# A change to a kernel

A Trainium2 kernel in raw Bass. Each change is traced through the code before it is run; then its result is given, and at the end why.

## The inputs

From the reference program:

~~~python
D_MODEL = 1024
BATCH = 1
SEQ = 512
DEPTH = 1
MEM_LEN = 256
MIX_WIDTH = D_MODEL
GDN_HEADS = 4
GDN_HEAD_DIM = 128
GDN_WIDTH = GDN_HEADS * GDN_HEAD_DIM
CFM_WIDTH = MIX_WIDTH - GDN_WIDTH
GDN_SHORT_CONV = 4
CHUNK = 64
CFM_KERNEL = 31
XATTN_HEADS = 4
XATTN_HEAD_DIM = D_MODEL // XATTN_HEADS
D_FF = 2816
FFN_CONV = 3
EPS = 1e-6
IN_COLS = 4 * GDN_WIDTH + 2 * GDN_HEADS + 2 * CFM_WIDTH
DEPTH_2 = 2
N_A_LAYERS = DEPTH_2 // 2
N_B_LAYERS = DEPTH_2 - N_A_LAYERS
RET_HEADS = 4
RET_QK_DIM = 256
RET_V_DIM = 512
RET_WIDTH = RET_HEADS * RET_V_DIM
RET_QK_WIDTH = RET_HEADS * RET_QK_DIM
RET_CHUNK = 128
ROPE_BASE = 10000.0
SB_HEADS = 8
SB_QK_DIM = 128
SB_V_DIM = 256
SB_QK_WIDTH = SB_HEADS * SB_QK_DIM
SB_WIDTH = SB_HEADS * SB_V_DIM
SB_BLOCK = 128
_drawn_inputs = setup_inputs
def setup_inputs(seed=0):
    out = dict(first_inputs(seed))
    for name, value in second_inputs(seed + 1).items():
        if name != "x":
            out[name + "_2"] = value
    return out
def setup_inputs(seed=0):
    import zlib
    import numpy as np
    out = dict(_drawn_inputs(seed))
    spreads = {}
    factors = {'cfm_ln_b': 3.114,
     'ffn_conv_b': 2.749,
     'ret_norm_post_2': 5.823,
     'kv_norm_2': 6.609,
     'sb_norm_pre_2': 6.175,
     'sb_norm_post_2': 6.991}
    for name, (base, spread) in spreads.items():
        noise = np.random.default_rng([zlib.crc32(name.encode()), seed]).standard_normal(out[name].shape)
        drawn = base * np.exp(spread * noise) if base else spread * noise
        out[name] = __import__('jax').numpy.asarray(drawn.astype(out[name].dtype))
    for name, factor in factors.items():
        out[name] = (out[name] * factor).astype(out[name].dtype)
    return out
~~~

## The kernel

This version passes the check below. Parts that the changes do not touch are left out, as marked.

~~~python
from contextlib import ExitStack
import numpy as np
import concourse.bass as bass
from concourse import mybir
F32 = mybir.dt.float32
F32R = mybir.dt.float32r
ALU = mybir.AluOpType
ACT = mybir.ActivationFunctionType
AXX = mybir.AxisListType.X
T = 512
NB = 4
EPS = 1e-6
NRAW = 3
NSPL = 4
SLAB = 1024
# ... lines 16 to 24 left out
CSH = ["id64", "mc", "ms", "e1", "e2", "e4", "e8", "e16", "e32"]
# ... lines 26 to 38 left out
    def wait_ge(self, sem, value):
        if self.had.get(sem.name, 0) < value:
            self.had[sem.name] = value
            self.e.wait_ge(sem, value)
# ... lines 43 to 45 left out
    def wait_ge(self, *a, **k):
        return self
    def then_inc(self, *a, **k):
        return self
# ... lines 50 to 54 left out
        self.both = first, last
# ... lines 56 to 76 left out
def bc(ap, n):
    return ap.unsqueeze(2).broadcast_to([ap.shape[0], ap.shape[1], n])
def bm(ap, n):
    return ap.unsqueeze(1).broadcast_to([ap.shape[0], n, ap.shape[1]])
# ... lines 81 to 108 left out
        o += g + v if p == 3 else v + g
    o += [("sout", 12 + i) for i in range(4)]
    return o
def program(nc, A, out):
    root = ExitStack()
    with root:
        def sem(n):
            return root.enter_context(nc.semaphore(n))
        def alloc(stack, name, shape, dt=F32):
            return stack.enter_context(nc.sbuf_tensor(name, shape, dt))
        def under(name, shape, dt):
            with ExitStack() as ph:
                return alloc(ph, name, shape, dt)
        PS = [root.enter_context(nc.psum_tensor(f"ps{i}", [128, 512], F32)) for i in range(8)]
        RAW = [alloc(root, f"raw{i}", [128, SLAB]) for i in range(NRAW)]
        SH = [alloc(root, f"sh{i}", [128, SLAB], F32R) for i in range(NSPL)]
        SL = [alloc(root, f"sl{i}", [128, SLAB], F32R) for i in range(NSPL)]
        XH = alloc(root, "xh", [128, 8, T], F32R)
        XL = alloc(root, "xl", [128, 8, T], F32R)
        X2HU = alloc(root, "x2hu", [128, 4, T], F32R)
        X2LU = alloc(root, "x2lu", [128, 4, T], F32R)
        PRM = alloc(root, "prm", [128, NPRM])
        IDN = alloc(root, "idn", [128, 128])
        ONE = alloc(root, "one", [128, 128])
        RB = alloc(root, "rb", [128, T])
        RC = alloc(root, "rc", [128, 16])
        MSQ = alloc(root, "msq", [128, 16])
        NH = alloc(root, "nh", [128, 16])
        EPB = alloc(root, "epb", [128, 1])
        SPLIT = under("split", [128, 1280], F32R)
        SQ = [alloc(root, f"sq{i}", [128, T]) for i in range(2)]
        DG = alloc(root, "dg", [128, T])
        SA = DG
        VH = under("vh", [128, 4, T], F32R)
        QK0 = alloc(root, "qk0", [128, 4, T])
        ACC = alloc(root, "acc", [128, 4, T])
        KQL = under("kql", [128, 4, T], F32R)
        KM = alloc(root, "km", [128, 8, 256])
        KQ = KM[:].rearrange("p (a b) m -> p a (b m)", b=2)
        VM = QK0[:].rearrange("p a t -> p (a t)").rearrange("p (b c) -> p b c", b=2)
        with ExitStack() as ph:
# ... lines 150 to 154 left out
            CH = alloc(ph, "ch", [128, len(CSH), 64])
# ... lines 156 to 175 left out
        X2H = Halves(alloc(root, "x2hd", [128, 4, T], F32R), X2HU)
        X2L = Halves(alloc(root, "x2ld", [128, 4, T], F32R), X2LU)
        H = alloc(root, "h", [128, 8, T])
        Y = alloc(root, "y", [128, 8, T])
# ... lines 180 to 185 left out
        with ExitStack() as ph:
            UP = [alloc(ph, f"up{i}", [128, T + 4]) for i in range(4)]
            UC = [alloc(ph, f"uc{i}", [128, T]) for i in range(4)]
# ... lines 189 to 214 left out
        QKS = (QK0, QK1)
# ... lines 216 to 223 left out
        QR, KR = KQ[:, 0:2, :], KQ[:, 2:4, :]
# ... lines 225 to 229 left out
        csh = {n: CH[:, i, :] for i, n in enumerate(CSH)}
# ... lines 231 to 252 left out
        def g3(x):
            return x.rearrange("p (g c) -> p g c", c=64)
        def v4(x):
            return x[:].rearrange("p (h b c) -> p h b c", h=2, b=NB)
        RR = (slice(0, 64), slice(64, 128))
        CHUNKS = [(h, tb, par) for h in range(2) for tb in range(NB) for par in range(2)]
        R1, R2, R3, R4 = ([XW[i][:], UW[i][:]] for i in range(4))
        UAW = [UN[p][0] for p in range(2)]
        UA = [UAW[p][:, 64:576] for p in range(2)]
        UL = [UN[p][1][:] for p in range(2)]
        UTF = KM[:, 2:6, :].rearrange("p a m -> p (a m)").rearrange("p (g c) -> p g c", c=128)
        UTT = [KM[:, 0:2, :].rearrange("p a m -> p (a m)"), UN[1][2][:]]
        UT, UX = ([R2[p][:, i * 512:i * 512 + 512] for p in range(2)] for i in range(2))
        UZ = [(UTT[p], UX[p]) for p in range(2)]
        KBANK = ((4, 5), (2, 3))
        WQ = [x[:].rearrange("p (g y c) -> p g y c", y=4, c=64) for x in (XWQ, UWQ)]
        def smp(p, i, n=8):
            return SMP[p][:, 8 * i:8 * i + n]
        def hb(x):
            return x.rearrange("p (h b) -> p h b", b=NB)
        def by_head(i, p):
            return sv3(i)[:, :, 2 * p:2 * p + 2].rearrange("p b h -> p h b")
        MSQK, RQK, NK, FJ, FK = 0, 2, 4, 5, 6
        LEVELS = (1, 2, 4, 8, 16, 32)
        def sig(n, step=1):
            return Sig(sem(n), step)
        d_prm, d_prs, d_cst, d_wab, d_mem, d_cm, d_ch, d_cs, d_dd, d_sb = (
            sig("d_" + n, 16) for n in ("prm", "prs", "cst", "wab", "mem", "cm", "ch", "cs", "dd", "sb"))
        d_x = [sig(f"d_x{i}", 16) for i in range(8)]
# ... lines 282 to 295 left out
        gmm, gdv, gac, ggp = (sig(n) for n in ("gdn_ps", "gdn_vec", "gdn_act", "gdn_pool"))
# ... lines 297 to 307 left out
        signals = [d_prm, d_prs, xsum, d_cst, d_wab, d_mem, d_cm, d_ch, d_cs, d_dd, d_sb, *d_x, *d_h, *d_w, *d_a, hi, lo, used, xh, xl,
                   x2h, x2l, sq, sa, cs, ms, pw, dg, rw, rb, hs, zero, hvp, yr, out_ps, hva, cv, cva, wabh, wabl, lgt, lgp, dcv, dca, vtp, vts,
                   gmm, gdv, gac, ggp, memh, meml, memq, mems, glv, gla, tpd, tpa, tpp, kmv, vma, gtv, gta, lnv, lna, lnp,
                   lnq, onv, onp, onq, ya, yv, hv, axm, axv, axa, ffv, ffa, rtv, rta, rtm, rtg, stv, sta, stm]
        order = weight_order()
        at = {key: j for j, key in enumerate(order)}
# ... lines 314 to 334 left out
        def wait_x(q, src, k, hf=1):
            h_, l_ = (x2h, x2l) if src[0] == "2" else (memh, meml) if src == "m" else (xh, xl)
            key = (src, k, hf) if src in ("b1", "b2", "b3", "b4", "2b4") else (src, k)
# ... lines 338 to 370 left out
        def tensor_program(e):
# ... lines 372 to 374 left out
            def bank(i):
                for s, key in rel[i]:
                    pe.wait_ge(*s[key])
                return PS[i]
            def views(j, c):
                return [x[j % NSPL][:].rearrange("p (k c) -> p k c", c=c) for x in (SH, SL)]
            def three(dst, wh, wl, ah, al, start, stop):
                e.matmul(dst, wh, ah, start=start, stop=False, skip_group_check=True)
                e.matmul(dst, wl, ah, start=False, stop=False, skip_group_check=True)
                return e.matmul(dst, wh, al, start=False, stop=stop, skip_group_check=True)
            def one(dst, a, b, start, stop):
                return e.matmul(dst, a, b, start=start, stop=stop, skip_group_check=True)
# ... lines 387 to 390 left out
            def slab(j, X, src, nk=8, N=T, mt=1, beats=2, at_bank=None):
                dst = [bank(i) for i in at_bank]
# ... lines 393 to 395 left out
                for m in range(mt):
                    c = slice(m * 128, m * 128 + 128)
                    for k in range(nk):
                        wait_x(pe, src, k)
                        t = three(dst[m][:, 0:N], wh[:, k, c], wl[:, k, c], X[0][:, k, 0:N], X[1][:, k, 0:N], k == 0,
# ... lines 401 to 406 left out
            def group(j0, moving, banks, nk=8, mt=1, ks=None, pre=None, post=None, lag=(0, 0, 1)):
                dst = [[PS[i] for i in b] for b in banks]
# ... lines 409 to 436 left out
            def tokens(j0, X, src, banks, nb=NB, beats=2):
                dst = [PS[i] for i in banks]
# ... lines 439 to 516 left out
            def decay():
# ... lines 518 to 522 left out
                one(b[:, 16:32], BLK, sv(1), False, True).then_inc(*gmm("cum"))
# ... lines 524 to 527 left out
                e.transpose(b[0:16, 0:128], sv(3), IDN[:]).then_inc(*gmm("g16"))
                rel[6] = [(dcv, "g16")]
                yield
                for p in range(2):
                    for h in range(2):
                        b = bank(6 + h)
                        pe.wait_ge(*dcv["g16"])
                        for tb in range(NB):
                            q = tb * 4 + 2 * p + h
                            t = one(b[:, tb * 128:tb * 128 + 128], IDN[0:16, q:q + 1].broadcast_to([16, 128]),
                                    G16, True, True)
                        t.then_inc(*gmm(("grow", p, h)))
# ... lines 540 to 542 left out
            def chain(p):
                QK = QKS[p]
                A_, B_ = KBANK[p]
                yield
                b = bank(B_)
                for h, tb, par in CHUNKS:
                    c = slice(tb * 128 + par * 64, tb * 128 + par * 64 + 64)
                    o = (h * 4 + tb) * 64
                    pe.wait_ge(*cva[4 + 2 * p + h])
                    t = one(b[RR[par], o:o + 64], QK[:, 2 + h, c], QK[:, 2 + h, c], True, True)
                t.then_inc(*gmm((p, "kk")))
                rel[B_] = [(gdv, (p, "lt"))]
# ... lines 555 to 557 left out
                for h in range(2):
                    b = bank(A_)
# ... lines 560 to 563 left out
                    rel[A_] = [(vts, (p, h))]
                    yield
                b = bank(B_)
                for h, tb, par in CHUNKS:
                    c = slice(tb * 128 + par * 64, tb * 128 + par * 64 + 64)
                    o = (h * 4 + tb) * 64
                    t = one(b[RR[par], o:o + 64], QK[:, 2 + h, c], QK[:, h, c], True, True)
                t.then_inc(*gmm((p, "qk")))
                rel[B_] = [(gdv, (p, "at"))]
                b = bank(A_)
                pe.wait_ge(*gdv[(p, "d1t")])
                for h, tb, par in CHUNKS:
                    o = (h * 4 + tb) * 64
                    R = RR[par]
                    t = one(b[R, o:o + 64], UL[p][R, o:o + 64], csh["id64"][R, :], True, True)
                t.then_inc(*gmm((p, "d", 0)))
                rel[A_] = [(gac, (p, "d", 0))]
# ... lines 581 to 603 stand in the diff
                    for tb in range(NB):
                        c = slice(tb * 128, tb * 128 + 128)
                        t = e.transpose(b[:, c], QK[:, 2 + h, c], IDN[:])
                    t.then_inc(*gmm((p, "keys", h)))
                    rel[KBANK[p][h]] = [(gdv, (p, "keys", h))]
                yield
                for h in range(2):
                    b = bank(KBANK[p][h])
                    pe.wait_ge(*gdv[(p, "tt")])
                    pe.wait_ge(*vts[(p, h)])
                    pe.wait_ge(*zero["utf"])
                    for tb in range(NB):
                        c = slice(tb * 128, tb * 128 + 128)
                        t = one(b[:, c], UTF[:, h * 4 + tb, :], hd(R1[p], h)[:, c], True, True)
                    t.then_inc(*gmm((p, "u", h)))
                    rel[KBANK[p][h]] = [(gac, (p, "u", h))]
                yield
                for h in range(2):
                    b = bank(KBANK[p][h])
                    pe.wait_ge(*gdv[(p, "keys", h)])
                    for tb in range(NB):
                        c = slice(tb * 128, tb * 128 + 128)
                        t = one(b[:, c], hd(R2[p], h)[:, c], UTF[:, h * 4 + tb, :], True, True)
                    t.then_inc(*gmm((p, "w", h)))
                    rel[KBANK[p][h]] = [(gac, (p, "w", h))]
# ... lines 629 to 632 left out
                for n in range(8):
                    tb, par = n // 2, n % 2
                    b = bank(6 + par)
                    pe.wait_ge(*gac[(p, "wq", 1)])
# ... lines 637 to 640 left out
                    t.then_inc(*gmm((p, "ws", n)))
                    yield
                    pe.wait_ge(*gdv[(p, "vn", n)])
                    if n < 7:
                        a = bank(A_)
                        for h in range(2):
                            t = one(a[:, h * 128:h * 128 + 128], hd(R4[p], h)[:, tb * 128:tb * 128 + 128],
                                    VNZ[par][:, h, :], True, True)
                        t.then_inc(*gmm((p, "kv", n)))
                        rel[A_] = [(gdv, (p, "s", n))]
                    pe.wait_ge(*gdv[(p, "at")])
                    for h in range(2):
                        o = (h * 4 + tb + par) * 64
                        t = one(b[:, h * 128:h * 128 + 128], UAW[p][:, o:o + 128], VNZ[par][:, h, :], False, True)
                    t.then_inc(*gmm((p, "o", n)))
                    rel[6 + par] = [(gac, (p, "tok", n))]
                    yield
                for h in range(2):
                    b = bank(6 + h)
                    pe.wait_ge(*gac[(p, "tok", 7)])
                    for tb in range(NB):
                        t = e.transpose(b[:, tb * 128:tb * 128 + 128], QK[:, h, tb * 128:tb * 128 + 128], IDN[:])
                    t.then_inc(*gmm((p, "otr", h)))
                yield
                rel[6], rel[7] = [(gac, (p, "ot", 0))], [(gac, (p, "ot", 1))]
# ... lines 666 to 762 left out
            def last_four(b, j, X_, src, nk=8, mt=1):
                for hf in range(2):
                    c = TH[hf]
                    for m in range(4, 8):
                        dst = bank(y_bank(m, hf))[:, 0:256]
# ... lines 768 to 1094 left out
        def scalar_program(e):
# ... lines 1096 to 1104 left out
            def ahead(n):
                while st["hi"] < min(n, NS):
# ... lines 1107 to 1110 left out
                    e.activation(SH[j % NSPL][:], RAW[j % NRAW][:], ACT.Copy).then_inc(*hi(j))
                    st["hi"] += 1
            def square(key, dst, src, *after):
                for w in after:
                    ac.wait_ge(*w)
                e.activation(dst, src, ACT.Square).then_inc(*sq(key))
# ... lines 1117 to 1150 left out
            def tile_hi(b, k, hf, g, dst, s, key, free):
                ac.wait_ge(*hv[(b, k, hf)])
                ac.wait_ge(*free)
                e.activation(dst[:, k, TH[hf]], H[:, k, TH[hf]], ACT.Copy, scale=prm(g[0], g[1] + k)).then_inc(
# ... lines 1155 to 1157 left out
            for what, i in START:
                if what == "x":
                    ac.wait_ge(*d_x[i][i])
                    e.activation(XH[:, i, :], xt(i), ACT.Copy, scale=prm("norm_g", i)).then_inc(*xh(("x", i)))
                else:
                    c = PART[what]
                    ac.wait_ge(*(d_w if what == "b" else d_a)[i][i])
                    e.activation(SH[i][:, c], RAW[i][:, c], ACT.Copy).then_inc(*hi(i if what == "b" else ("a", i)))
# ... lines 1166 to 1170 left out
            e.activation(WABP[:, :, 0:8], WAB8, ACT.Copy).then_inc(*wabh(0))
# ... lines 1172 to 1177 left out
            def conv_act(n):
                p, i = n // 6, n % 6
                tile = (i // 2) * 4 + 2 * p + i % 2
                dst = QKS[p][:, i, :] if i < 4 else hd(R2[p], i - 4)
# ... lines 1182 to 1184 left out
                e.activation(dst, PS[CVB[n]][:], ACT.Silu).then_inc(*cva(tile))
            def decay():
# ... lines 1187 to 1193 left out
                for p in range(2):
                    for h in range(2):
                        ac.wait_ge(*gmm[("grow", p, h)])
# ... lines 1197 to 1204 left out
                e.activation(UA[p], UA[p], ACT.Relu, scale=-1.0).then_inc(*dca(("relu", p)))
                ac.wait_ge(*dca[("relu", p)])
                e.activation(UA[p], UA[p], ACT.Exp, scale=-1.0).then_inc(*dca(("dec", p)))
            def chain(p):
                QK = QKS[p]
                yield
                for h in range(2):
                    ac.wait_ge(*cva[2 * p + h])
                    e.activation(Q2[p][:, h, :], QK[:, h, :], ACT.Square, scale=QSCALE).then_inc(*gac((p, "sq", h)))
                yield
                for _ in range(4):
                    yield
                for n_ in range(6):
                    ac.wait_ge(*gmm[(p, "d", n_)])
                    e.activation(UT[p], PS[KBANK[p][0]][:], ACT.Copy).then_inc(*gac((p, "d", n_)))
                    yield
                yield
                yield
                for h in range(2):
                    ac.wait_ge(*gmm[(p, "u", h)])
                    e.activation(hd(R3[p], h), PS[KBANK[p][h]][:], ACT.Copy).then_inc(*gac((p, "u", h)))
                yield
                QF = QK[:, 0:2, :].rearrange("p h t -> p (h t)").rearrange("p (g q c) -> p g q c", q=2, c=64)
                for h in range(2):
                    g = slice(4 * h, 4 * h + 4)
                    ac.wait_ge(*gmm[(p, "w", h)])
                    e.activation(WQ[p][:, g, 0:4:3, :], PS[KBANK[p][h]][:].rearrange("p (b q c) -> p b q c", q=2, c=64),
                                 ACT.Copy).then_inc(*gac((p, "w", h)))
                    ac.wait_ge(*gdv[(p, "qe", 1)])
                    e.activation(WQ[p][:, g, 1:3, :], QF[:, g, :, :], ACT.Copy).then_inc(*gac((p, "wq", h)))
                yield
                def tok(n):
                    tb, RO = n // 2, RR[1 - n % 2]
                    ac.wait_ge(*gmm[(p, "o", n)])
                    ac.wait_ge(*gac[(p, "wq", 1)])
                    e.activation(QK[RO, 0:2, tb * 128:tb * 128 + 128],
                                 PS[6 + n % 2][RO, 0:256].rearrange("p (h c) -> p h c", c=128), ACT.Copy).then_inc(
                        *gac((p, "tok", n)))
# ... lines 1243 to 1249 left out
                for h in range(2):
                    ac.wait_ge(*gmm[(p, "otr", h)])
                    for par in range(2):
                        t = e.activation(QK[:, h, :].rearrange("p (b q c) -> p b q c", q=2, c=64)[:, :, par, :],
                                         PS[6 + h][:].rearrange("p (b q c) -> p b q c", q=2, c=64)[:, :, 1 - par, :], ACT.Copy)
                        if par:
                            t.then_inc(*gac((p, "ot", h)))
            def mem():
                for k in range(8):
                    ac.wait_ge(*d_mem["mem"])
                    e.activation(MXH[:, k, :], mt(k), ACT.Copy, scale=prm("mem_g", k)).then_inc(*memh(("m", k)))
# ... lines 1261 to 1267 left out
            def taps_gp(c):
                for j in range(31):
# ... lines 1270 to 1274 left out
                    else:
# ... lines 1276 to 1280 left out
                        e.activation(tmps[j % 2], src, ACT.Copy, scale=w).then_inc(*tpa((c, j)))
# ... lines 1282 to 1343 left out
            def cfm_tail(c):
# ... lines 1345 to 1348 left out
                e.activation(X2H[:, 4 + c, :], ACC[:, c, :], ACT.Copy).then_inc(*x2h(("2mix", 4 + c)))
            def gdn_out(p):
                for h in range(2):
                    ac.wait_ge(*gac[(p, "ot", h)])
# ... lines 1353 to 1369 left out
            def head_hi(k):
                ac.wait_ge(*onv[(k // 2, "fin", k % 2)])
                e.activation(X2H[:, k, :], GT[:, k, :], ACT.Copy).then_inc(*x2h(("2mix", k)))
            def mem_v(cg, j):
                for tb in range(2):
# ... lines 1375 to 1377 left out
                    e.activation(VM[:, tb, cg * 512:cg * 512 + 512], PS[2 * cg + tb][:],
                                 ACT.Copy, scale=LNC[:, 2 + tb:3 + tb]).then_inc(*vma((cg, tb)))
# ... lines 1380 to 1417 left out
            def y_first(y, b, m, j, bk, src_used=None):
# ... lines 1419 to 1421 left out
                e.activation(Y[:, m, :], PS[bk][:], ACT.Copy).then_inc(*ya((y, m)))
            def y_half(b, m, hf, j, mt=1):
                if b < 3:
# ... lines 1425 to 1427 left out
                    e.activation(Y[:, m, TH[hf]], src, ACT.Copy).then_inc(*ya((f"y{b}", m, hf)))
# ... lines 1429 to 1470 left out
            def attend(h):
# ... lines 1472 to 1486 left out
                for mb in range(2):
# ... lines 1488 to 1490 left out
                    e.activation(PT[:, mb, :], PS[4 + mb][:], ACT.Copy).then_inc(*axa(("pt", h, mb)))
                yield
                for et in range(2):
                    ac.wait_ge(*axm[("o", h, et)])
                    ac.wait_ge(*used[47])
                    e.activation(X2H[:, 2 * h + et, :], PS[4 + et][:], ACT.Copy).then_inc(*x2h(("2o", 2 * h + et)))
# ... lines 1497 to 1514 left out
            for part, (a0, b0) in enumerate(FFN):
                n = 2 * (b0 - a0)
                src = f"2f{part}"
                def up_act(i, part=part, src=src, j=j):
# ... lines 1519 to 1521 left out
                    else:
                        ac.wait_ge(*ffv[("m", part, i)])
                        ac.wait_ge(*used[j - 1])
                        e.activation(X2H[:, i // 2, :], UC[(i - 1) % 4][:], ACT.Copy).then_inc(*x2h((src, i // 2)))
# ... lines 1526 to 1553 left out
            def retain(h):
                for s in range(NB):
                    c = slice(SOFF[s], SOFF[s] + (4 - s) * 128)
                    ac.wait_ge(*rtv[("sc", h, s)])
                    e.activation(SPLIT[:, c], SC[:, c], ACT.Copy).then_inc(*rta(("sh", h, s)))
# ... lines 1559 to 1565 left out
                for et in range(4):
# ... lines 1567 to 1572 left out
                    e.activation(X2H[:, kk, :], PS[4 + et % 2][:], ACT.Copy).then_inc(*x2h((f"2r{h // 2}", kk)))
                    if et % 2:
                        yield
            def rot_hi(h, q):
                ac.wait_ge(*rtv[("rot", h, q, 1)])
                e.activation((QRH, KRH)[q], (QR, KR)[q], ACT.Copy).then_inc(*rta(("qh", h, q)))
            FIRST_ROUT = at[("rout", 0)]
            gated = [False] * 4
            for h in range(4):
# ... lines 1582 to 1594 left out
                for tb in range(NB):
# ... lines 1596 to 1598 left out
                    e.activation(VH[:, tb, :], PS[RVB[h][tb]][:], ACT.Copy, scale=RC[:, tb:tb + 1]).then_inc(*rta(("v", h, tb)))
# ... lines 1600 to 1632 left out
            def scores(p, h):
                ZZ = ZZS[h]
                for s in range(NB):
                    n, o = (4 - s) * 128, SOFF[s]
                    if n > 128:
# ... lines 1638 to 1641 left out
                        e.activation(ZZ[:, o + 128:o + n], PS[4 + s % 2][:, 128:n], ACT.Copy).then_inc(
# ... lines 1643 to 1659 left out
            def high(p, h):
                ac.wait_ge(*stv[("sp", p, h)])
                e.activation(SPLIT[:, LONG], SP[:, LONG], ACT.Copy).then_inc(*sta(("sh", p, h)))
# ... lines 1663 to 1693 left out
            def values(p, h):
                for et in range(2):
# ... lines 1696 to 1701 left out
                    e.activation(MH[:, kk, :], GS[:, kk, :], ACT.Copy).then_inc(*x2h((f"2s{p}", kk)))
# ... lines 1703 to 1720 left out
            for p in range(4):
                if p == 0:
                    ac.wait_ge(*d_sb["low"])
                    e.activation(UPR[:], LOW[:], ACT.Identity, scale=-1.0, bias=1.0)
                    e.activation(LWR[:], LOW[:], ACT.Copy).then_inc(*sta("lwr"))
# ... lines 1726 to 1769 left out
            for k, i in OUT_PE.items():
                ac.wait_ge(*out_ps[k])
                e.activation(H[:, k, TH[1]], PS[i][:, 0:256], ACT.Copy).then_inc(*hva(k))
        def vector_program(e):
# ... lines 1774 to 1782 left out
            def low(n):
                while st["lo"] < min(n, NS):
                    j = st["lo"]
                    ve.wait_ge(*hi[j])
                    e.tensor_tensor(SL[j % NSPL][:], RAW[j % NRAW][:], SH[j % NSPL][:].bitcast(F32),
                                    ALU.subtract).then_inc(*lo(j))
                    st["lo"] += 1
            def diag(dst, n, col):
                return e.tensor_tensor(dst.rearrange("p (a b) -> p a b", b=128), bm(IDN[:], n), bc(col, 128), ALU.mult)
# ... lines 1792 to 1801 left out
            for what, i in START:
                if what == "x":
                    ve.wait_ge(*xh[("x", i)])
                    e.scalar_tensor_tensor(XL[:, i, :], xt(i), prm("norm_g", i), XH[:, i, :].bitcast(F32), ALU.mult,
                                           ALU.subtract).then_inc(*xl(("x", i)))
                else:
                    c, key = PART[what], i if what == "b" else ("a", i)
                    ve.wait_ge(*hi[key])
                    e.tensor_tensor(SL[i][:, c], RAW[i][:, c], SH[i][:, c].bitcast(F32), ALU.subtract).then_inc(*lo(key))
# ... lines 1811 to 1818 left out
            e.tensor_tensor(WABP[:, :, 8:16], WAB8, WABP[:, :, 0:8].bitcast(F32), ALU.subtract).then_inc(*wabl(0))
# ... lines 1820 to 1839 left out
            def decay():
                yield
                ve.wait_ge(*gmm["cum"])
                e.tensor_copy(SMV[:, 80:112], PS[6][:, 0:32]).then_inc(*dcv("cum"))
                ve.wait_ge(*dcv["cum"])
                e.tensor_tensor(sv(7), sv(4), sv(3), ALU.subtract).then_inc(*dcv("rest"))
                yield
                ve.wait_ge(*gmm["g16"])
                e.tensor_copy(G16, PS[6][0:16, 0:128]).then_inc(*dcv("g16"))
                yield
                for p in range(2):
                    for h in range(2):
                        ve.wait_ge(*gmm[("grow", p, h)])
                        ve.wait_ge(*dca[("ea", p, h)])
                        b = PS[6 + h]
                        for par in range(2):
                            R = RR[par]
                            t = e.tensor_tensor(g3(UA[p][R, h * 256:h * 256 + 256]),
                                                b[R, :].rearrange("p (b q c) -> p b q c", q=2, c=64)[:, :, par, :],
                                                bc(sv3(3)[:, :, 2 * p + h][R], 64), ALU.subtract)
                            if par:
# ... lines 1861 to 1863 left out
            def chain(p):
                QK = QKS[p]
                A_, B_ = (PS[i] for i in KBANK[p])
                yield
                ve.wait_ge(*gmm[(p, "kk")])
                ve.wait_ge(*d_ch["ch"])
                KD = hd(R3[p], 0)
                e.tensor_tensor(g3(KD), g3(B_[:]), bm(csh["id64"], 8), ALU.mult).then_inc(*gdv((p, "kd")))
                ve.wait_ge(*gdv[(p, "kd")])
                e.tensor_reduce(smp(p, MSQK), g3(KD), AXX, ALU.add).then_inc(*gdv((p, "kn")))
# ... lines 1874 to 1887 left out
                for h in range(2):
                    ve.wait_ge(*vtp[(p, h)])
                    ve.wait_ge(*gdv[(p, "nk")])
                    e.tensor_tensor(h3(R1[p], h), A_[:].rearrange("p (b c) -> p b c", c=128),
# ... lines 1892 to 1894 left out
                ve.wait_ge(*gmm[(p, "kk")])
                ve.wait_ge(*ggp[(p, "ul")])
                e.tensor_tensor(UL[p], UL[p], B_[:], ALU.mult).then_inc(*gdv((p, "lt")))
                ve.wait_ge(*d_ch["ch"])
                ve.wait_ge(*gdv[(p, "lt")])
                e.scalar_tensor_tensor(g3(UL[p]), bm(csh["id64"], 8), 2.0, g3(UL[p]), ALU.mult, ALU.add).then_inc(
                    *gdv((p, "d1t")))
                ve.wait_ge(*gdv[(p, "d1t")])
                e.tensor_tensor(g3(UZ[p][0]), g3(UL[p]), bm(csh["e1"], 8), ALU.mult).then_inc(*gdv((p, "z", 0)))
                yield
                ve.wait_ge(*gmm[(p, "qk")])
# ... lines 1906 to 1912 stand in the diff
                    else:
                        ve.wait_ge(*zero["utf"])
                        for par in range(2):
                            R = RR[par]
                            t = e.tensor_tensor(UTF[R, :, R], g3(B_[:])[R], bm(csh["id64"][R, :], 8), ALU.subtract)
                        t.then_inc(*gdv((p, "tt")))
                    if n_ < 2:
                        h = n_
                        ve.wait_ge(*dca[("ea", p, h)])
                        e.tensor_tensor(QK[:, h, :], QK[:, h, :], hd(R4[p], h), ALU.mult).then_inc(*gdv((p, "qe", h)))
                        e.tensor_copy(EG[p][:, h, :], hd(R4[p], h)[:, 63:T:64]).then_inc(*gdv((p, "eg", h)))
                    yield
                for h in range(2):
                    ve.wait_ge(*gmm[(p, "keys", h)])
                    ve.wait_ge(*gdv[(p, "fk")])
                    ve.wait_ge(*gdv[(p, "eg", 1)])
                    ve.wait_ge(*dca["eg"])
                    b3 = (A_, B_)[h][:].rearrange("p (b c) -> p b c", c=128)
# ... lines 1931 to 1938 left out
                for n in range(8):
                    tb, R = n // 2, RR[n % 2]
                    ve.wait_ge(*gac[(p, "u", 1)])
                    ve.wait_ge(*gmm[(p, "ws", n)])
                    e.tensor_tensor(VNZ[n % 2][R, :, :], U4[R, :, tb, :],
                                    PS[6 + n % 2][R, 0:256].rearrange("p (h c) -> p h c", h=2), ALU.subtract).then_inc(
                        *gdv((p, "vn", n)))
                    yield
                    if n < 7:
                        ve.wait_ge(*gmm[(p, "kv", n)])
                        ve.wait_ge(*(gdv[(p, "s", n - 1)] if n else ggp[(p, "s0")]))
                        for h in range(2):
                            t = e.scalar_tensor_tensor(SS[:, h, :], SS[:, h, :], EG[p][:, h, n:n + 1],
                                                       A_[:, h * 128:h * 128 + 128], ALU.mult, ALU.add)
# ... lines 1953 to 1955 left out
            def mem():
                for k in range(8):
                    ve.wait_ge(*memh[("m", k)])
                    e.scalar_tensor_tensor(MXL[:, k, :], mt(k), prm("mem_g", k), MXH[:, k, :].bitcast(F32), ALU.mult,
                                           ALU.subtract).then_inc(*meml(("m", k)))
# ... lines 1961 to 1972 left out
            def taps(c):
                for q in range(31):
# ... lines 1975 to 1983 left out
                    else:
                        ve.wait_ge(*tpd[(c, q - 1)])
                        if c == 1 and q == TAP_HOP:
                            ve.wait_ge(*gac[(0, "w", 1)])
# ... lines 1988 to 2002 left out
            e.tensor_tensor(av, av, bm(PRM[:, PCOL["dtb"]:PCOL["dtb"] + 4], 4), ALU.add).then_inc(*dcv("ab1"))
            def log_decay():
# ... lines 2005 to 2009 left out
                e.scalar_tensor_tensor(sv3(1), sv3(1), -1.0, bm(LNC[:, 12:16], 4), ALU.mult, ALU.mult).then_inc(*dcv("g"))
# ... lines 2011 to 2089 left out
            def gdn_out(p):
                QK = QKS[p]
                yield
                for h in range(2):
                    ve.wait_ge(*gac[(p, "sq", h)])
# ... lines 2095 to 2108 left out
            def head_lo(k):
                ve.wait_ge(*x2h[("2mix", k)])
                e.tensor_tensor(X2L[:, k, :], GT[:, k, :], X2H[:, k, :].bitcast(F32), ALU.subtract).then_inc(
# ... lines 2112 to 2114 left out
            for i, (kind, n) in enumerate(KEYS_GATES):
                if i == 10:
                    side.add(gdn_out(0))
                if kind == "mk":
# ... lines 2119 to 2121 left out
                    if n == 0:
                        ve.wait_ge(*gmm[(0, "w", 1)])
                    if n == 2:
                        ve.wait_ge(*gmm[(1, "w", 1)])
# ... lines 2126 to 2159 left out
            for k in range(8):
                if 0 < k < 5:
                    ve.wait_ge(*x2h[("2mix", 3 + k)])
                    e.tensor_tensor(X2L[:, 3 + k, :], ACC[:, k - 1, :], X2H[:, 3 + k, :].bitcast(F32),
                                    ALU.subtract).then_inc(*x2l(("2mix", 3 + k)))
# ... lines 2165 to 2182 left out
            def boundary(b, j, j0, gpost, pres):
# ... lines 2184 to 2188 left out
                def second(k, hf):
                    c = TH[hf]
                    ve.wait_ge(*hv[(b, k, hf)])
                    for g, hi_, lo_, s, s2, key in pres:
                        ve.wait_ge(*s[(key, k, hf)])
                        e.scalar_tensor_tensor(lo_[:, k, c], H[:, k, c], prm(g[0], g[1] + k), hi_[:, k, c].bitcast(F32),
                                               ALU.mult, ALU.subtract).then_inc(*s2((key, k, hf)))
# ... lines 2196 to 2232 left out
            def attend(h):
# ... lines 2234 to 2252 left out
                for et in range(2):
                    kk = 2 * h + et
                    ve.wait_ge(*x2h[("2o", kk)])
                    e.tensor_tensor(X2L[:, kk, :], PS[4 + et][:], X2H[:, kk, :].bitcast(F32), ALU.subtract).then_inc(
# ... lines 2257 to 2284 left out
            def late_lo():
                for part, i in late:
                    ve.wait_ge(*x2h[(f"2f{part}", i // 2)])
                    e.tensor_tensor(X2L[:, i // 2, :], UC[(i - 1) % 4][:], X2H[:, i // 2, :].bitcast(F32),
                                    ALU.subtract).then_inc(*x2l((f"2f{part}", i // 2)))
                late.clear()
            def up(part, a0, i, j):
# ... lines 2292 to 2310 left out
                if i % 2:
                    A_ = UC[(i - 1) % 4]
                    ve.wait_ge(*ffa[("s", part, i - 1)])
                    ve.wait_ge(*ffv[("c", part, i)])
                    e.tensor_tensor(A_[:], A_[:], C[:], ALU.mult).then_inc(*ffv(("m", part, i)))
# ... lines 2316 to 2355 left out
            def rot(h, q):
                dst = (QR, KR)[q]
# ... lines 2358 to 2365 left out
                e.tensor_tensor(dst[:, 0, :], dst[:, 0, :], TM[2][:], ALU.subtract).then_inc(*rtv(("rot", h, q, 0)))
# ... lines 2367 to 2370 left out
                e.tensor_tensor(dst[:, 1, :], dst[:, 1, :], TM[2][:], ALU.add).then_inc(*rtv(("rot", h, q, 1)))
# ... lines 2372 to 2380 left out
            def score_lo(h, s):
                c = slice(SOFF[s], SOFF[s] + (4 - s) * 128)
                ve.wait_ge(*rta[("sh", h, s)])
                e.tensor_tensor(SCL[:, c], SC[:, c], SPLIT[:, c].bitcast(F32), ALU.subtract).then_inc(
                    *rtv(("sl", h, s)))
            def retain(h):
# ... lines 2387 to 2406 left out
                for tb in range(NB):
# ... lines 2408 to 2413 left out
                    e.bn_aggr(BN[:, tb, 6:8], BN[:, tb, 0:6]).then_inc(*rtv(("b2", h, tb)))
                    ve.wait_ge(*rtv[("b2", h, tb)])
# ... lines 2416 to 2428 left out
                for et in range(4):
# ... lines 2430 to 2432 left out
                    e.tensor_tensor(X2L[:, kk, :], PS[4 + et % 2][:], X2H[:, kk, :].bitcast(F32),
                                    ALU.subtract).then_inc(*x2l((src, kk)))
# ... lines 2435 to 2437 left out
            for h in range(4):
# ... lines 2439 to 2447 left out
                for g in range(3):
                    beat(2)
                    low(j + 4 + g + 4)
                    if g:
                        q = g - 1
                        ve.wait_ge(*rta[("qh", h, q)])
                        e.tensor_tensor((QRL, KRL)[q], (QR, KR)[q], (QRH, KRH)[q].bitcast(F32), ALU.subtract).then_inc(
                            *rtv(("ql", h, q)))
                for tb in range(NB):
# ... lines 2457 to 2459 left out
                    e.scalar_tensor_tensor(VL[:, tb, :], PS[RVB[h][tb]][:], RC[:, tb:tb + 1],
                                           VH[:, tb, :].bitcast(F32), ALU.mult, ALU.subtract).then_inc(
# ... lines 2462 to 2502 left out
            def lower(p, h):
                ve.wait_ge(*sta[("sh", p, h)])
                e.tensor_tensor(SPL[:, LONG], SP[:, LONG], SPLIT[:, LONG].bitcast(F32),
                                ALU.subtract).then_inc(*stv(("sl", p, h)))
            def differences(p, h):
                ZZ = ZZS[h]
                for s in (3, 2, 1, 0):
                    n, o = (4 - s) * 128, SOFF[s]
                    ve.wait_ge(*stm[("c", p, h, s)])
                    e.tensor_tensor(ZZ[:, o:o + n], ZZ[:, o:o + n], PS[5 if s == 3 else 4][:, T - n:T],
                                    ALU.subtract).then_inc(*stv(("c", p, h, s)))
# ... lines 2514 to 2542 left out
            def weights_lo(p, h, i):
                c = slice(SOFF[2 * i], (SOFF[2], 1280)[i])
                ve.wait_ge(*sta[("w", p, h, 2 * i)])
                e.tensor_tensor(ZLS[h][:, c], ZZS[h][:, c], ZHS[h][:, c].bitcast(F32), ALU.subtract).then_inc(
                    *stv(("wl", p, h, i)))
            def values(p, h):
                for et in range(2):
# ... lines 2550 to 2558 left out
                    e.tensor_tensor(ML[:, kk, :], GS[:, kk, :], MH[:, kk, :].bitcast(F32), ALU.subtract).then_inc(
# ... lines 2560 to 2578 left out
            for p in range(4):
# ... lines 2580 to 2607 left out
                for part in ("gv" if p == 3 else "vg"):
                    if part == "v":
# ... lines 2610 to 2612 left out
                        for tb in range(NB):
# ... lines 2614 to 2616 left out
                            e.scalar_tensor_tensor(VLS[:, tb, :], PS[SVB[p][tb]][:], RC[:, tb:tb + 1],
                                                   VH[:, tb, :].bitcast(F32), ALU.mult, ALU.subtract).then_inc(
# ... lines 2619 to 2648 left out
        def pool_program(e):
# ... lines 2650 to 2694 left out
            def decay():
                for _ in range(4):
                    yield
                for p in range(2):
                    po.wait_ge(*dca[("dec", p)])
                    po.wait_ge(*d_ch["ch"])
                    e.tensor_tensor(g3(UA[p]), g3(UA[p]), bm(csh["mc"], 8), ALU.mult).then_inc(*ggp((p, "mc")))
                    yield
            def chain(p):
# ... lines 2704 to 2710 left out
                e.tensor_tensor(g3(UA[p]), g3(UA[p]), bc(smp(p, FJ), 64), ALU.mult).then_inc(*ggp((p, "ua")))
                po.wait_ge(*ggp[(p, "ua")])
                e.tensor_tensor(g3(UL[p]), g3(UA[p]), bm(csh["ms"], 8), ALU.mult).then_inc(*ggp((p, "ul")))
# ... lines 2714 to 2717 left out
                if p:
                    po.wait_ge(*gdv[(0, "s", 6)])
                    po.wait_ge(*gmm[(0, "o", 7)])
# ... lines 2721 to 2789 left out
        def sync_program(e):
# ... lines 2791 to 2817 left out
            e.dma_start(CH[:], A["csh"]).then_inc(*d_ch("ch"))
# ... lines 2819 to 2865 left out
def constants():
    i = np.arange(128)
    p, c = i[:, None], i[None, :]
    same = (p // 64) == (c // 64)
# ... lines 2870 to 2876 left out
    csh = np.stack([m[n].astype(np.float32) for n in CSH], 1)
# ... lines 2878 to 2903 left out
    I = {k: np.asarray(v) for k, v in inputs.items()}
# ... lines 2905 to 2947 left out
~~~

## The check

Each version is built for the chip and then run in the instruction-level simulator with its race detector on. The run must end, and the outputs must be finite and agree with the reference within bounds. A version can fail by a data race, a semaphore race, a deadlock, NaN or inf, wrong values, a read of memory that it has not written, or a refusal by the build. The simulator fills memory that was never written with NaN and refuses most reads of bytes that still belong to an earlier tile.

## Change 1, to the kernel above

~~~diff
--- before.py
+++ after.py
@@ -581,23 +581,27 @@
                 yield
                 for n_ in range(6):
                     Z = UZ[p][n_ % 2]
-                    b = bank(B_)
+                    bt = bank(B_)
                     pe.wait_ge(*gac[(p, "d", n_)])
                     pe.wait_ge(*gdv[(p, "z", n_)])
-                    for h, tb, par in CHUNKS:
-                        o = (h * 4 + tb) * 64
-                        R = RR[par]
-                        t = one(b[R, o:o + 64], UT[p][R, o:o + 64], Z[R, o:o + 64], True, True)
-                    t.then_inc(*gmm((p, "dt", n_)))
-                    rel[B_] = [(gdv, (p, "z", n_ + 1) if n_ < 5 else (p, "tt"))]
                     if n_ < 5:
-                        b = bank(A_)
-                        for h, tb, par in CHUNKS:
-                            o = (h * 4 + tb) * 64
-                            R = RR[par]
-                            t = one(b[R, o:o + 64], Z[R, o:o + 64], UT[p][R, o:o + 64], True, True)
+                        bd = bank(A_)
+                    for turn in range(2 if n_ < 5 else 1):
+                        for tb in range(NB):
+                            for h in range(2):
+                                for par in range(2):
+                                    o = (h * 4 + tb) * 64
+                                    R, RO = (RR[par ^ (h and (n_ + q) % 2)] for q in range(2))
+                                    if h == turn or n_ == 5:
+                                        t = one(bt[RO, o:o + 64], UT[p][R, o:o + 64], Z[R, o:o + 64], True, True)
+                                    else:
+                                        t = one(bd[RO, o:o + 64], Z[R, o:o + 64], UT[p][R, o:o + 64], True, True)
+                    if n_ < 5:
                         t.then_inc(*gmm((p, "d", n_ + 1)))
-                        rel[A_] = [(gac, (p, "d", n_ + 1))]
+                        rel[A_], rel[B_] = [(gac, (p, "d", n_ + 1))], [(gdv, (p, "z", n_ + 1))]
+                    else:
+                        t.then_inc(*gmm((p, "dt")))
+                        rel[B_] = [(gdv, (p, "tt"))]
                     yield
                 for h in range(2):
                     b = bank(KBANK[p][h])
@@ -1906,7 +1910,7 @@
                 e.tensor_tensor(UA[p], UA[p], B_[:], ALU.mult).then_inc(*gdv((p, "at")))
                 yield
                 for n_ in range(6):
-                    ve.wait_ge(*gmm[(p, "dt", n_)])
+                    ve.wait_ge(*gmm[(p, "d", n_ + 1) if n_ < 5 else (p, "dt")])
                     if n_ < 5:
                         e.tensor_tensor(g3(UZ[p][(n_ + 1) % 2]), g3(B_[:]), bm(csh[f"e{LEVELS[n_ + 1]}"], 8),
                                         ALU.mult).then_inc(*gdv((p, "z", n_ + 1)))
~~~

### Trace

1. Diff in order.
- Hunk 1, PE `chain(p)`, `for n_ in range(6)`: `b` becomes `bt = bank(B_)` and `bd = bank(A_)`. The two separate loops over `CHUNKS` become one nest `turn, tb, h, par`. Output partitions become `RO`, which can differ from the operand rows `R`. The signals `(p, "dt", n_)` give way to `(p, "d", n_ + 1)` for n_ < 5 and a single `(p, "dt")` at n_ = 5. `rel` for both banks is set after the nest. Banks are 4 and 5 for p = 0, and 2 and 3 for p = 1.
- Hunk 2, vector `chain(p)`: the wait moves to `(p, "d", n_ + 1)` for n_ < 5 and to `(p, "dt")` for n_ = 5.

2. The index expression is `RR[par ^ (h and (n_ + q) % 2)]`.
- For h = 0 it yields R = RO = RR[par] at every level.
- For h = 1, n_ = 0: par 0 reads rows 0-63 and writes 64-127; par 1 reads 64-127 and writes 0-63.
- For h = 1, n_ = 1: par 0 reads 64-127 and writes 0-63.
- For h = 1, n_ = 5: par 0 reads 64-127 and writes 0-63; par 1 reads 0-63 and writes 64-127.
Each level's RO is the next level's R, and six swaps bring every chunk home before `UTF[R, :, R]` is built from `B_`. Both `UT` and `Z` at n_ = 0 are in the ordinary places, which matches R = RR[par].

3. Is every (bank, partition half, column) written once per level? For n_ < 5, turn 0 sends h = 0 to `bt` and h = 1 to `bd`; turn 1 sends h = 1 to `bt` and h = 0 to `bd`. Columns `o = (h * 4 + tb) * 64` cover 0-255 for h = 0 and 256-511 for h = 1, with both halves hit by the two values of par. Each bank gets 16 blocks of 64x64. At n_ = 5 the one turn sends all 16 blocks to `bt`. Coverage is full, so `ACT.Copy` of the whole of `A_` and the vector multiply of the whole of `B_` read written data.

4. Do the swapped halves meet the right masks? Vector multiplies by `bm(csh["e2"], 8)` and so on, per partition. The construction of `m[n]` is in lines left out. The same masks served both chunk parities before, and that needs one 64x64 pattern in both halves for the recursion to be uniform. The printed lines show no half-dependent mask, and values look preserved.

5. Signals. At n_ = 0 PE waits `gac d 0` and `gdv z 0`, then issues 32 matmuls, and the last carries `d 1`. The Trainium skill, on TensorE, says that matmuls start and complete in program order, so `d 1` covers both banks and all reads of `UT` and `Z`. Scalar waits `d 1`, then overwrites `UT`; vector waits `d 1`, then reads `B_` into `UZ[1]`. At n_ = 3 the signal is `d 4`, vector writes `UZ[0]`, and its level-2 reads ended before `d 3`. At n_ = 4 the signal is `d 5`, which gates scalar copy 5 and `z 5`. At n_ = 5 the signal is `dt`, which vector awaits before `tt`. The printed waits on the old triple key are all replaced; waits in left-out lines cannot be judged.

6. Bank release and deadlock. `bank(A_)` at level n waits `gac d n`, already awaited. `bank(B_)` waits `gdv z n`, or `at` at n_ = 0. Nothing in the scalar or vector work for level n needs a PE signal later than `d n`. No cycle forms. After the loop `A_` is free through `gac d 5`, and `B_` through `tt`.

7. Operand legality: K = 64 at rows 0 or 64, output at partition 0 or 64, N = 64. Tile positions (0, 64) and (64, 0) are 32-aligned and agree with the operands' starts. Every matmul has start True and stop True and nothing accumulates, so clearing of `has_written` harms nothing.

8. Can these tiles meet inside one PSUM bank? The old loops wrote rows 0-63 only to partitions 0-63 and rows 64-127 only to 64-127, so two row tiles never shared a bank and quadrant. The Trainium skill, on PSUM, states that two TensorE writes from different row tiles of one tiling mode into one bank x quadrant at the same time raise the collision error, measured at 4 or more fp32 columns; software must keep them apart. Program order does not do that, because row tiles of one tiling mode run concurrently.

9. Within turn 0 at n_ = 0: `bt` takes (rows 0, out 0) and (rows 64, out 64); `bd` takes (rows 0, out 64) and (rows 64, out 0). Each bank half has one row tile, so the split by bank works inside the turn.

10. The turn boundary at n_ = 0: the last block of turn 0 is tb 3, h 1, par 1, which is rows 64-127 to `bd[0:64, 448:512]`. The next is turn 1, tb 0, h 0, par 0: rows 0-63 to `bd[0:64, 0:64]`. Same bank 4, same quadrants 0 and 1, different row tiles, adjacent in the queue, no wait between.

11. Level n_ = 5 lacks even the bank split. For tb = 0 the order is: rows 0 to `bt` out 0; rows 64 to `bt` out 64; then h = 1, par 0: rows 64 to `bt[0:64, 256:320]`; then rows 0 to `bt[64:128, 256:320]`. The first and third write bank 5, partitions 0-63, from different row tiles with one matmul between; the second and fourth do the same at 64-127. This repeats for tb = 1, 2, 3. The only semaphore act is `then_inc` on the last. Nothing separates these writes.

12. Could operand dependence separate them? The first and third use disjoint row groups (0-63, 64-127), the case in which TensorE lets tiles overlap. The second and third share rows 64-127, but not columns (out 64 against out 0), so no array tile is shared. Nothing printed closes this.

13. Weighing: values, signals, coverage and releases hold. The remaining fault is the PSUM conflict between row tiles, met first at the turn boundary of n_ = 0 and densely at n_ = 5. It shows only if the race detector follows bank conflicts inside TensorE's own queue, which leaves some chance of a pass. The forecast is a data race of the PSUM bank conflict kind.

Verdict before the run: it fails with a data race (chance of passing: 35 in 100).

### Result

The version failed with a data race.

~~~text
PsumBankConflict: PSUM bank conflict (core 0): PE WRITE(ps4) and the earlier PE WRITE(ps4) both use PSUM bank 4, partitions 0-31, and nothing orders them: the earlier instruction is PE instruction #330 and engine PE is only synchronized with PE instructions through #305. PSUM collision: two Tensor Engine matmuls from different row tiles (stationary operands at SBUF partitions 64 and 0, tiling mode 64x64) write the same PSUM bank quadrant (partitions 0-63 and 0-63) without ordering. The PE array runs different row tiles of one tiling mode concurrently; on trn2 this is NRT error 1004 (PSUM_COLLISION) at 4 or more fp32 columns per matmul and silently wrong sums at 1-2 columns.
Prior Instruction I-446 :  PE Matmult out=[dt.float32@ps4_set+448:[[512, 64], [1, 64]]] in=[dt.float32@u_xq_set+132544:[[2048, 64], [1, 64]], dt.float32@km_set+131520:[[2048, 64], [1, 64]]] start_tensor_calc=True stop_tensor_calc=True tile_size=(64, 64) tile_position=(64, 0) 
Current Instruction I-447 :  PE Matmult out=[dt.float32@ps4_set:[[512, 64], [1, 64]]] in=[dt.float32@u_xq_set+1024:[[2048, 64], [1, 64]], dt.float32@km_set:[[2048, 64], [1, 64]]] start_tensor_calc=True stop_tensor_calc=True tile_size=(64, 64) tile_position=(0, 0) 
~~~

## Trying a fix

Step 10 found this fault: I-446 (PE #330) is its last turn 0 block at ps4 column 448, I-447 its first turn 1 block. PE is synchronized only through #305. Step 11's n_ = 5 writes need the same wait, placed between the two values of h.

~~~diff
--- before.py
+++ after.py
@@ -587,7 +587,10 @@
                     if n_ < 5:
                         bd = bank(A_)
-                    for turn in range(2 if n_ < 5 else 1):
+                    for turn in range(2):
+                        if turn:
+                            t.then_inc(*gmm((p, "turn", n_)))
+                            pe.wait_ge(*gmm[(p, "turn", n_)])
                         for tb in range(NB):
-                            for h in range(2):
+                            for h in (range(2) if n_ < 5 else (turn,)):
                                 for par in range(2):
                                     o = (h * 4 + tb) * 64
~~~

Matmuls complete in order, so waiting for the last block of turn 0 orders every earlier write before turn 1. Inside a turn each bank quadrant has one row tile, now at n_ = 5 too. The new key adds 12 increments made by PE alone, and the wait needs nothing from another engine. What is left is a fault the first one hid, likely a mask in a left-out line that differs between partition halves; that risk looks small. Chance of passing: 86 in 100.

The patched version passed the check.

The pass confirms that PE's wait on its own count orders the two turns, and that values hold with the half swap; the patched version was not run on a chip. The patch cures the fault: every bank half changes its row tile at that point, so the order is needed. It gives up overlap across the turns, and at `n_` = 5 the mixing of both heads. That part was not tested alone.

## Why change 1 failed

The deciding rule is in the message and in the Trainium skill's PSUM page: different row tiles of one tiling mode run concurrently and must not write one bank x quadrant at once. The kernel before the change was protected because `b[R, ...]` paired each output half with its own row tile. A chip would be harmed too: these matmuls have 64 fp32 columns, and the page measured error 1004 at 4 or more. The failing version itself was not run on a chip.

The trace in hindsight. Step 10 decided it, naming the very pair of writes. Step 13's doubt, whether the detector follows conflicts inside TensorE's own queue, is settled: it does. Step 11's second place, level 5, is real by the same rule, but the failing run stopped earlier; the patched version orders that place too, and no run had the first place mended alone. Step 4 rested on left-out mask lines and step 5 left open any waits in left-out lines. The failing run settled neither; the patched version keeps the half swap, the masks and the new signals, and its pass bears out both steps, as well as step 6 on deadlock.

To carry over. When matmuls from different row tiles of one tiling mode can write one PSUM bank, list for each bank and quadrant the row tiles that write it, across loop boundaries too, and require that a wait, on PE's own count or through another engine, or an explicit drain orders the writes wherever two differ.
